# A change to a kernel

A Trainium2 kernel in raw Bass. Each change is traced through the code before it is run; then its result is given, and at the end why.

## The inputs

From the reference program:

~~~python
D_MODEL = 1024
BATCH = 1
SEQ = 256
DEPTH = 2
N_A_LAYERS = DEPTH // 2
N_B_LAYERS = DEPTH - N_A_LAYERS
NSA_HEADS = 16
NSA_HEAD_DIM = D_MODEL // NSA_HEADS
NSA_KV_GROUPS = 2
NSA_HEADS_PER_GROUP = NSA_HEADS // NSA_KV_GROUPS
NSA_KV_WIDTH = NSA_KV_GROUPS * NSA_HEAD_DIM
NSA_GATE_WIDTH = 3 * NSA_HEADS
NSA_IN_WIDTH = D_MODEL + 6 * NSA_KV_WIDTH + NSA_GATE_WIDTH
CMP_BLOCK = 32
CMP_STRIDE = 16
CMP_MLP_HIDDEN = 128
SLC_BLOCK = 64
SLC_TOPK = 16
WINDOW = 512
NSA_Q_BLOCK = 64
FORCE_BONUS = 1000.0
DIFF_HEADS = 8
DIFF_HEAD_DIM = D_MODEL // (2 * DIFF_HEADS)
DIFF_V_DIM = 2 * DIFF_HEAD_DIM
DIFF_Q_BLOCK = 128
ROPE_THETA = 500000.0
ROPE_FRACTION = 4
D_FF = 2816
DEEPNORM_ALPHA = (2 * DEPTH) ** 0.25
DEEPNORM_BETA = (8 * DEPTH) ** -0.25
NORM_EPS = 1e-5
NEG = -1e30
kernel_name = 'yoco_nsa_diffattn_macaron_deepnorm'
~~~

The reference program's inputs, by name, type and shape:

~~~text
x: float32 [1, 256, 1024]
ffn1_w_gate: float32 [2, 1024, 2816]
ffn1_w_up: float32 [2, 1024, 2816]
ffn1_w_down: float32 [2, 2816, 1024]
ffn2_w_gate: float32 [2, 1024, 2816]
ffn2_w_up: float32 [2, 1024, 2816]
ffn2_w_down: float32 [2, 2816, 1024]
ln_g: float32 [2, 3, 1024]
ln_b: float32 [2, 3, 1024]
a_w_in: float32 [1, 1024, 1840]
a_cmp_pos_k: float32 [1, 32, 64]
a_cmp_w1_k: float32 [1, 2048, 128]
a_cmp_b1_k: float32 [1, 128]
a_cmp_w2_k: float32 [1, 128, 64]
a_cmp_pos_v: float32 [1, 32, 64]
a_cmp_w1_v: float32 [1, 2048, 128]
a_cmp_b1_v: float32 [1, 128]
a_cmp_w2_v: float32 [1, 128, 64]
a_w_out: float32 [1, 1024, 1024]
b_w_kv_shared: float32 [1024, 2048]
b_w_q: float32 [1, 1024, 1024]
b_lambda_q1: float32 [1, 64]
b_lambda_k1: float32 [1, 64]
b_lambda_q2: float32 [1, 64]
b_lambda_k2: float32 [1, 64]
b_subln_g: float32 [1, 128]
b_w_out: float32 [1, 1024, 1024]
~~~

## The kernel

This version passes the check below. Parts that the changes do not touch are left out, as marked.

~~~python
from contextlib import ExitStack
import concourse.bass as bass
from concourse import mybir
F32 = mybir.dt.float32
F32R = mybir.dt.float32r
BF16 = mybir.dt.bfloat16
ALU = mybir.AluOpType
ACT = mybir.ActivationFunctionType
AX = mybir.AxisListType
P = 128
SEQ, D, FF, DEPTH = 256, 1024, 2816, 2
TOKS = SEQ // P
KT = D // P
FT = FF // P
NSA_HEADS, NSA_GROUPS, DH = 16, 2, 64
CMP_BLOCK, CMP_STRIDE, HID = 32, 16, 128
# ... lines 17 to 19 left out
ROT = DH // 4
KV_COLS = 6 * NSA_GROUPS * DH + 3 * NSA_HEADS
# ... lines 22 to 44 left out
    for tok in range(TOKS):
# ... lines 46 to 55 left out
DIFF_NORM_STEP = {0: 6, 1: 8, 2: 12}
OUT_HIGH_STEPS = {8: (0,), 9: (1, 2), 10: (3,), 11: (4, 5), 12: (6,), 13: (7,)}
OUT_LOW_STEPS = {9: (0,), 10: (1, 2), 11: (3,), 12: (4, 5), 13: (6,), 14: (7,)}
# ... lines 59 to 65 stand in the diff
             6: ((("qr", 1, 2),), (("qr", 1, 3),))}
DIFF_QUERY_STEPS = {0: (4, 5), 1: (6,), 2: (7,)}
def job_steps(jobs):
# ... lines 69 to 78 left out
def count_events():
    unit, fill, turn = {}, {}, []
# ... lines 81 to 85 left out
    for stage in STAGES:
        groups = ("first", "down") if stage.startswith("ffn") else range(2) if stage in ("nsa_in", "kv") else range(1)
        for g in groups:
            for tok in range(TOKS):
                fill[stage, g, tok] = e
# ... lines 91 to 106 stand in the diff
                if tr:
                    turn.append(("p", "nsa", i - 2))
                if i in PCT_STEPS:
                    turn.append(("pc", PCT_STEPS.index(i)))
                for part in LATE_PARTS["nsa"].get(i, ()):
                    turn.append(("qr", "nsa", 1, part))
                if i in TILE0_DONE["nsa"]:
                    turn.append(("x", "nsa_o", 0, TILE0_DONE["nsa"].index(i)))
            pair("x", "nsa_o", 1)
        if stage == "diff_q":
            turn.extend([(name, "diff", tok, part) for name, tok, part in DIFF_EARLY])
            for i, _, tr, pv in job_steps(DIFF_JOBS):
                first, second = DIFF_LATE.get(i, ((), ()))
                turn.extend([(name, "diff", tok, part) for name, tok, part in first])
                if tr:
                    turn.append(("p", "diff", i - 2))
                turn.extend([(name, "diff", tok, part) for name, tok, part in second])
                if i in TILE0_DONE["diff"]:
                    turn.append(("x", "diff_o", 0, TILE0_DONE["diff"].index(i)))
            pair("x", "diff_o", 1)
        if stage in NORM_OF and stage != "ffn3":
# ... lines 128 to 134 stand in the diff
        in_stage = 4 if g == "first" else UNITS_FFN
    else:
# ... lines 137 to 151 left out
def build_program(nc, x_in, x_turned, const, squares_in, w_gate_up, w_downs, ln_g, ln_b, w_in, w_out_a,
                  cmp_pos, cmp_w1, cmp_b1, cmp_w2, w_kv, w_q, lambdas, subln_g, w_out_b, out):
    with ExitStack() as ctx:
        def sb(name, shape, dt=F32, scope=ctx):
            return scope.enter_context(nc.sbuf_tensor(name, shape, dt))
        def sem(name):
            return ctx.enter_context(nc.semaphore(name))
# ... lines 159 to 164 left out
        xt_hi, xt_lo = xt[:, 0], xt[:, 1]
# ... lines 166 to 169 left out
        id_r = sb("id_r", [P, P + DH], F32R)
# ... lines 171 to 174 left out
        w2_sb = sb("w2_sb", [P, 2, DH])
        w2k2 = sb("w2k2", [P, 2, DH])
        lam_in = sb("lam_in", [P, 4, DH])
# ... lines 178 to 191 left out
        with late:
            k_nat = sb("k_nat", [P, TOKS, D], scope=late)
# ... lines 194 to 202 left out
        nsa = ExitStack()
        with nsa:
            kv_a = sb("kv_a", [P, TOKS, KV_COLS], scope=nsa)
            nq = sb("nq", [P, TOKS, D], scope=nsa)
            nqs = sb("nqs", [P, NSA_HEADS, SEQ], F32R, nsa)
            nks = sb("nks", [P, 2, 2, NSA_GROUPS, SEQ], F32R, nsa)
            blk = sb("blk", [P, 2, CMP_BLOCK // 2, NSA_GROUPS * N_CMP], scope=nsa)
            w1v = sb("w1v", [P, CMP_BLOCK // 2, HID], scope=nsa)
# ... lines 211 to 213 left out
            vcb = sb("vcb", [P, NSA_GROUPS, 8, DH], scope=nsa)
# ... lines 215 to 219 left out
        lam_pr = y[:, 0, 0:2 * DH].rearrange("p (a d) -> p a d", d=DH)
# ... lines 221 to 223 left out
        dq = k_nat
        nqt = y[:].rearrange("p t (k s) -> p (t k) s", s=SEQ)
# ... lines 226 to 239 stand in the diff
        acc = ctx.enter_context(nc.psum_tensor("acc", [P, 4, 512], F32))
        trb = ctx.enter_context(nc.psum_tensor("trb", [P, 2, 512], F32))
        aux = ctx.enter_context(nc.psum_tensor("aux", [P, 2, 512], F32))
        half_gate, half_up = [aux[:]], [acc[:, 0:2]]
        full_gate, full_up = [trb[:], acc[:, 0:2]], [aux[:], acc[:, 2:4]]
# ... lines 245 to 276 left out
        tr_full = sem("tr_full")
        tr_hi = sem("tr_hi")
        tr_free = [sem(f"tr_free{bank}") for bank in range(2)]
        beside_hi = sem("beside_hi")
        beside_ready = sem("beside_ready")
# ... lines 282 to 288 left out
        rope_done = sem("rope_done")
# ... lines 290 to 292 left out
        cmp_ready = sem("cmp_ready")
# ... lines 294 to 316 left out
        swap = id_r[:, DH:DH + P]
# ... lines 318 to 334 left out
        def _(sp):
# ... lines 336 to 343 left out
            def load_ffn(stage):
# ... lines 345 to 355 left out
                def first_group():
                    def turned(part):
# ... lines 358 to 407 left out
        def _(pool):
# ... lines 409 to 419 left out
            def load_norm(k):
                if k:
                    pool.wait_ge(x_ready, 2 * k)
                if k in (1, 4):
                    kind, jobs = ("nsa", NSA_JOBS) if k == 1 else ("diff", DIFF_JOBS)
                    pool.wait_ge(tr_full, TURN_OF["p", kind, len(jobs) - 1] + 1)
# ... lines 426 to 443 left out
            def split_unit(n, quarters=range(4)):
# ... lines 445 to 447 left out
                for q in quarters:
                    part = slice(q * k * c // 4, (q + 1) * k * c // 4)
                    hi = w_hi[:, slot, part]
# ... lines 451 to 467 left out
            pool.dma_start(w1v[:], cmp_w1[1].rearrange("(l p) h -> p l h", p=P)).then_inc(w1_in, 16)
            for tok in range(TOKS):
# ... lines 470 to 472 left out
                ins.then_inc(rope_done, 1)
                pool.wait_ge(rope_done, tok + 1)
            for tok in range(TOKS):
                pool.wait_ge(acc_free, FILL_OF["nsa_in", 1, tok] + 1)
                pool.wait_ge(tr_full, TURN_OF["q", tok, 1] + 1)
                if tok:
                    pool.wait_ge(rope_done, 3)
                rotate(heads_of(nq, tok, 0, 16), tok, 16).then_inc(rope_done, 1)
# ... lines 481 to 485 left out
            for tok in range(TOKS):
                pool.wait_ge(acc_free, FILL_OF["kv", 0, tok] + 1)
                if tok:
                    pool.wait_ge(rope_done, 5)
                rotate(heads_of(k_nat, tok, 0, 16), tok, 16).then_inc(rope_done, 1)
            load_norm(3)
            inverse_root(3)
            def rotate_queries(tok, half):
# ... lines 494 to 497 left out
                pool.wait_ge(rope_done, 6 + 2 * tok + half)
                rotate(heads_of(dq, tok, half * 512, 8), tok, 8).then_inc(rope_done, 1)
            def swap_keys(tok):
                for half in range(2):
                    for part in (2 * half, 2 * half + 1):
                        t = TURN_OF["kr", "diff", tok, part]
                        pool.wait_ge(tr_free[t % 2], t // 2 + 1)
                    at = slice(8 * half, 8 * half + 8), slice(tok * P, (tok + 1) * P)
                    for to, of in ((0, DH), (DH, 0)):
                        pool.dma_start(dks[to:to + DH, 1, at[0], at[1]], dks[of:of + DH, 0, at[0], at[1]]).then_inc(
# ... lines 508 to 525 left out
        def _(act):
            def split_unit(n, slot, in_count, used):
# ... lines 528 to 531 left out
                act.activation(w_hi[:, slot, 0:k * c], raw[:, slot, 0:k * c], ACT.Copy).then_inc(hi_ready, 1)
# ... lines 533 to 535 left out
            def high_part(name, dst):
                act.wait_ge(tr_full, TURN_OF[name] + 1)
                turned = trb[:, TURN_OF[name] % 2].rearrange("p (k c) -> p k c", c=P)
                if name[1] == "diff_o":
                    act.activation(dst, turned, ACT.Copy, scale=sub_g[:, 0:1]).then_inc(tr_hi, 1)
                else:
                    act.activation(dst, turned, ACT.Copy).then_inc(tr_hi, 1)
            def copy_turned(name, dst):
                t = TURN_OF[name]
                act.wait_ge(tr_full, t + 1)
                act.activation(dst, trb[:, t % 2].rearrange("p (k c) -> p k c", c=P), ACT.Copy).then_inc(
                    tr_free[t % 2], 1)
# ... lines 548 to 554 stand in the diff
                        ins = act.activation(dst[:, 2 * m:2 * m + 2], src[:, m], ACT.Copy)
                else:
                    ins = act.activation(dst, src, ACT.Copy)
                ins.then_inc(beside_hi, 1)
# ... lines 559 to 565 left out
            def ffn_stage(stage, pending):
# ... lines 567 to 574 left out
                def wide_high(parts, count, kt):
                    for part in range(parts):
                        act.wait_ge(wide_gated, count + part)
                        act.activation(ht_hi[:, bass.ds(kt + 2 * part, 2), :],
                                       h_nat[:, part].rearrange("p (k s) -> p k s", s=SEQ), ACT.Copy).then_inc(wide_hi, 1)
# ... lines 580 to 613 left out
            def exps(kind, jobs, i, base):
# ... lines 615 to 618 left out
                if i >= 3:
                    act.wait_ge(tr_full, TURN_OF["p", kind, i - 3] + 1)
# ... lines 621 to 629 left out
            def copy_p(kind, j):
                copy_turned(("p", kind, j), turned_probs[:, j % 2].rearrange("p (k c) -> p k c", c=P))
            def copy_joined(j):
                t = TURN_OF["p", "diff", j]
                act.wait_ge(tr_full, t + 1)
                act.activation(turned_probs[:, j % 2, 0:2 * P], trb[:, t % 2, 0:2 * P], ACT.Copy).then_inc(
                    tr_free[t % 2], 1)
# ... lines 637 to 643 left out
            def split_parts(n, parts):
# ... lines 645 to 647 left out
                for q in parts:
                    part = slice(q * k * c // 4, (q + 1) * k * c // 4)
                    act.activation(w_hi[:, slot, part], raw[:, slot, part], ACT.Copy).then_inc(
                        out_hi, 1)
            def split_piece(j, k):
                part = slice(k * 512, (k + 1) * 512)
                act.wait_ge(piece_in[j][k], 16)
                act.activation(w_hi[:, j, part], raw[:, j, part], ACT.Copy).then_inc(piece_hi, 1)
            def turned_high(part):
                kts = slice(2 * part, 2 * part + 2)
                act.wait_ge(turned_in[part], 16)
                act.activation(xt_hi[:, kts], x_raw[:, kts], ACT.Copy).then_inc(turned_hi, 1)
# ... lines 660 to 669 left out
            def duplicate(tok):
                act.wait_ge(acc_free, FILL_OF["nsa_in", 0, tok] + 1)
                for j, c in enumerate((KC, VC)):
                    src = kv_a[:, tok, c:c + 2 * DH].rearrange("p (g d) -> p g d", d=DH).unsqueeze(2)
                    ins = act.activation(y[:, tok, j * 256:(j + 1) * 256].rearrange("p (g r d) -> p g r d", g=2, r=2),
                                         bc(src, P, 2, 2, DH), ACT.Copy)
# ... lines 676 to 680 left out
            for k in range(2):
                split_beside(k)
            act.wait_ge(small_in, 80)
            for b in range(2):
                act.wait_ge(hid_full, b + 1)
                act.activation(hid[:, b, :], aux[:, b, 0:2 * N_CMP], ACT.Gelu_apprx_tanh,
# ... lines 687 to 701 stand in the diff
            compressed_exp(0)
            for i, sc, tr, pv in job_steps(NSA_JOBS):
                if tr:
                    copy_p("nsa", i - 2)
                for part in LATE_PARTS["nsa"].get(i, ()):
                    copy_heads(("qr", "nsa"), 1, part, nqs)
                if sc:
                    exps("nsa", NSA_JOBS, i, 0)
# ... lines 710 to 716 stand in the diff
            n0 = UNIT_OF["nsa_out"]
            deviations("nsa_out", 0)
# ... lines 719 to 723 left out
            n0 = UNIT_OF["kv"]
            x_high("ffn1", 1)
# ... lines 726 to 732 stand in the diff
            act.activation(lam[:, 0:2], lam[:, 0:2], ACT.Exp).then_inc(lam_exp, 1)
            def copy_keys_or_queries(name, tok, part):
                copy_heads((name, "diff"), tok, part, {"kr": dks[:, 0], "qr": dqs}[name])
# ... lines 736 to 748 stand in the diff
                    copy_keys_or_queries(name, tok, part)
                if sc:
                    exps("diff", DIFF_JOBS, i, len(NSA_JOBS))
                if tr:
                    copy_joined(i - 2)
# ... lines 754 to 760 stand in the diff
                    squares_of(DIFF_JOBS[pv][0])
            x_high("diff_o", 1)
# ... lines 763 to 772 left out
        def _(dve):
# ... lines 774 to 778 left out
            def split_unit(n, slot, ready):
                dve.wait_ge(hi_ready, ready)
                k, c = unit_shape(n)
                dve.tensor_tensor(w_lo[:, slot, 0:k * c], raw[:, slot, 0:k * c],
                                  w_hi[:, slot, 0:k * c].bitcast(F32), ALU.subtract).then_inc(lo_ready, 1)
# ... lines 784 to 786 left out
            def low_part(name, hi, lo):
                t = TURN_OF[name]
                dve.wait_ge(tr_hi, SPLIT_OF[name] + 1)
                turned = trb[:, t % 2].rearrange("p (k c) -> p k c", c=P)
                if name[1] == "diff_o":
                    dve.scalar_tensor_tensor(lo, turned, sub_g[:, 0:1], hi.bitcast(F32), ALU.mult,
                                             ALU.subtract).then_inc(tr_free[t % 2], 1)
                else:
                    dve.tensor_tensor(lo, turned, hi.bitcast(F32), ALU.subtract).then_inc(tr_free[t % 2], 1)
            def x_low(of, tok, parts=range(2)):
                for part in parts:
                    at = slice(4 * part, 4 * part + 4), slice(tok * P, (tok + 1) * P)
                    low_part(("x", of, tok, part), xt_hi[:, at[0], at[1]], xt_lo[:, at[0], at[1]])
            def split_beside(k):
                dve.wait_ge(beside_hi, k + 1)
                hi, lo, src = beside[k][:, :, 0, :], beside[k][:, :, 1, :], rotated[k]
                if len(src.shape) == 4:
                    for m in range(2):
                        ins = dve.tensor_tensor(lo[:, 2 * m:2 * m + 2], src[:, m],
                                                hi[:, 2 * m:2 * m + 2].bitcast(F32), ALU.subtract)
                else:
                    ins = dve.tensor_tensor(lo, src, hi.bitcast(F32), ALU.subtract)
                ins.then_inc(beside_ready, 1)
            def copy_turned(name, dst, k=4):
                t = TURN_OF[name]
                dve.wait_ge(tr_full, t + 1)
                dve.tensor_copy(dst, trb[:, t % 2].rearrange("p (k c) -> p k c", k=k)).then_inc(tr_free[t % 2], 1)
            def norm(stage, tok, meanwhile=None):
# ... lines 815 to 827 left out
                link(dve.scalar_tensor_tensor(x[:, tok, :], y[:, tok, :], total[:, tok, 1:2], norm_gb[:, 0, :],
                                              ALU.subtract, ALU.mult))
# ... lines 830 to 834 left out
            def ffn_stage(stage, pending):
# ... lines 836 to 841 left out
                def summed(to, pairs, done):
                    for part, banks in enumerate(pairs):
                        dve.tensor_reduce(to[:, part].rearrange("p (b s) -> p b s", s=SEQ),
                                          banks.rearrange("p b (a s) -> p b s a", a=2), AX.X, ALU.add).then_inc(done, 1)
                def wide_gates(pairs, used):
# ... lines 847 to 858 left out
                def wide_low(parts, count, kt):
                    for part in range(parts):
                        dve.wait_ge(wide_hi, count + part)
                        dve.tensor_tensor(ht_lo[:, bass.ds(kt + 2 * part, 2), :],
                                          h_nat[:, part].rearrange("p (k s) -> p k s", s=SEQ),
                                          ht_hi[:, bass.ds(kt + 2 * part, 2), :].bitcast(F32),
                                          ALU.subtract).then_inc(wide_done, 1)
# ... lines 866 to 878 left out
                for tok in range(TOKS):
                    at = slice(0, 4), slice(tok * P, (tok + 1) * P)
# ... lines 881 to 907 left out
            def last_norm():
# ... lines 909 to 925 left out
                for cols in halves:
                    ins = dve.scalar_tensor_tensor(y[:, tok, cols], y[:, tok, cols], mean_var[:, tok, 0:1],
                                                   norm_gb[:, 0, cols], ALU.subtract, ALU.mult)
# ... lines 929 to 946 left out
            def split_piece(j, k):
                part = slice(k * 512, (k + 1) * 512)
                dve.wait_ge(piece_hi, 4 * j + k + 1)
                dve.tensor_tensor(w_lo[:, j, part], raw[:, j, part], w_hi[:, j, part].bitcast(F32),
                                  ALU.subtract).then_inc(piece_lo, 1)
            def turned_low(part):
                kts = slice(2 * part, 2 * part + 2)
                dve.wait_ge(turned_hi, part + 1)
                dve.tensor_tensor(xt_lo[:, kts], x_raw[:, kts], xt_hi[:, kts].bitcast(F32), ALU.subtract)
            dve.memset(diag_bf[:], 1.0).then_inc(warm_ready, 1)
            for j in range(4):
# ... lines 958 to 963 left out
                if j == 2:
# ... lines 965 to 967 left out
                    dve.tensor_copy(id_r[:, P:P + DH], squares[:, 0:DH]).then_inc(masks_ready, 1)
# ... lines 969 to 984 left out
            for b in range(2):
                if b:
                    for k in range(2):
                        split_beside(k)
                t = TURN_OF["kc", b]
                dve.wait_ge(tr_full, t + 1)
                for g in range(NSA_GROUPS):
                    for r in range(2):
                        rr = slice(r * DH, (r + 1) * DH)
                        lanes = trb[rr, t % 2, g * SEQ:(g + 1) * SEQ].rearrange("p (c l r) -> p c l r", l=8, r=2)
                        for a in range(2):
                            ins = dve.tensor_tensor(
                                blk[rr, b, 8 * a:8 * a + 8, g * N_CMP:(g + 1) * N_CMP],
                                lanes[:, a:a + N_CMP, :, r].rearrange("p c l -> p l c"),
                                bc(pos_sb[rr, b, 8 * a:8 * a + 8].unsqueeze(2), DH, 8, N_CMP), ALU.add)
                ins.then_inc(tr_free[t % 2], 1)
            def queries_out(tok):
                filled(dve, "nsa_in", 1, tok)
                dve.tensor_scalar(nq[:, tok, :], acc[:, 2 * tok:2 * tok + 2].rearrange("p a c -> p (a c)"),
                                  DH ** -0.5, None, ALU.mult).then_inc(acc_free, 1)
# ... lines 1005 to 1010 stand in the diff
            for g in range(NSA_GROUPS):
# ... lines 1012 to 1017 stand in the diff
                ins = dve.tensor_copy(kcb[rr, :, r, 0:N_CMP],
                                      aux[rr, 0, 64:64 + 2 * N_CMP].rearrange("p (g c) -> p g c", g=2))
            ins.then_inc(cmp_ready, 1)
            dve.wait_ge(cmp_full, 2)
            heads8 = cst[:, C_HEAD:C_HEAD + 8].unsqueeze(2)
            for g in range(NSA_GROUPS):
# ... lines 1024 to 1030 stand in the diff
            dve.reciprocal(gates, gates)
            queries_out(1)
            def compressed_shift(tok):
# ... lines 1034 to 1038 left out
                dve.tensor_tensor(cs[:, tok], cs[:, tok], bc(cmax[:, tok, :].unsqueeze(2), P, NSA_HEADS, 16),
                                  ALU.subtract).then_inc(cs_shifted, 1)
            def copy_compressed(tok):
                t = TURN_OF["pc", tok]
                dve.wait_ge(tr_full, t + 1)
                dve.tensor_copy(pct[:, 2 * tok:2 * tok + 2], trb[:, t % 2, 0:2 * P].rearrange("p (k c) -> p k c", k=2)).then_inc(
                    tr_free[t % 2], 1)
# ... lines 1046 to 1051 left out
            def mix_views(turn):
                tok, g = NSA_TURNS[turn]
                o = nq[:, tok, g * 8 * DH:(g * 8 + 8) * DH].rearrange("p (h d) -> p h d", d=DH)
                return [o] + [b.rearrange("p (h d) -> p h d", d=DH) for b in branch]
# ... lines 1056 to 1060 left out
            def nsa_mix(turn):
                tok, g = NSA_TURNS[turn]
                h0 = g * 8
                heads = slice(h0, h0 + 8)
# ... lines 1065 to 1071 left out
                for j, (to, (bank, f)) in enumerate(zip(dst, parts)):
# ... lines 1073 to 1076 left out
                    ins = dve.tensor_tensor(to, bank.rearrange("p (h d) -> p h d", d=DH),
                                            bc(f.unsqueeze(2), P, 8, DH), ALU.mult)
# ... lines 1079 to 1082 left out
            for i, sc, tr, pv in job_steps(NSA_JOBS):
# ... lines 1084 to 1088 left out
                    nsa_add(NSA_JOBS[pv - 1][0])
                if i == 0:
                    copy_queries(1)
# ... lines 1092 to 1098 stand in the diff
                    nsa_mix(NSA_JOBS[pv][0])
                if i in TILE0_DONE["nsa"]:
                    x_low("nsa_o", 0, [TILE0_DONE["nsa"].index(i)])
# ... lines 1102 to 1107 left out
            for tok in range(TOKS):
                filled(dve, "kv", 0, tok)
                dve.tensor_copy(k_nat[:, tok, :], acc[:, 2 * tok:2 * tok + 2].rearrange("p a c -> p (a c)")).then_inc(
# ... lines 1111 to 1119 left out
            def copy_heads(name, tok, part):
                dst = {"kr": dks[:, 0], "qr": dqs}[name]
                copy_turned((name, "diff", tok, part), dst[:, 4 * part:4 * part + 4, tok * P:(tok + 1) * P])
            def diff_queries_out(tok, half):
                if half == 1:
                    filled(dve, "diff_q", 0, tok)
                elif tok == 0:
# ... lines 1127 to 1133 stand in the diff
                slot, (k, c) = n % SLOTS, unit_shape(n)
                for q in parts:
                    part = slice(q * k * c // 4, (q + 1) * k * c // 4)
                    dve.wait_ge(out_hi, 4 * (n - n0 - 4) + q + 1)
                    if q == 3:
                        dve.wait_ge(lo_ready, n)
                    ins = dve.tensor_tensor(w_lo[:, slot, part], raw[:, slot, part], w_hi[:, slot, part].bitcast(F32),
# ... lines 1141 to 1153 stand in the diff
            dve.tensor_scalar(lam[:, 3:4], lam[:, 2:3], LAMBDA_INIT, None, ALU.subtract)
# ... lines 1155 to 1170 stand in the diff
                width = P * (tok + 1)
                hs = slice(heads[0], heads[-1] + 1)
# ... lines 1173 to 1176 left out
                for k, h in enumerate(heads):
# ... lines 1178 to 1194 left out
            for i, sc, tr, pv in job_steps(DIFF_JOBS):
# ... lines 1196 to 1201 left out
                if i and i - 1 < len(DIFF_JOBS):
                    join_maps(i - 1)
# ... lines 1204 to 1210 stand in the diff
                    if i == DIFF_NORM_STEP[turn]:
                        diff_norm(turn)
# ... lines 1213 to 1222 left out
        def _(pe):
            def three(out_ap, s_hi, s_lo, hi, lo, first, last):
                pe.matmul(out_ap, s_hi, hi, start=first, stop=False)
                pe.matmul(out_ap, s_hi, lo, start=False, stop=False)
                return pe.matmul(out_ap, s_lo, hi, start=False, stop=last)
            def columns_unit(n, j, tok, inner=None):
                hi, lo = weights(w_hi, n), weights(w_lo, n)
                cols = hi.shape[2]
                for k in range(4):
                    if inner and k in inner:
                        inner[k]()
                    kt = 4 * (j % 2) + k
                    ins = three(acc[:, 2 * tok + j // 2, 0:cols], xt_hi[:, kt, tok * P:(tok + 1) * P],
                                xt_lo[:, kt, tok * P:(tok + 1) * P], hi[:, k, :], lo[:, k, :], kt == 0, kt == KT - 1)
                return ins
            def rows_unit(s_hi, s_lo, tiles):
                def emit(n, j, tok, halves=range(2)):
                    hi, lo = weights(w_hi, n), weights(w_lo, n)
                    for k in range(2):
                        kt = 2 * j + k
                        sh, sl = (s[:, kt, tok * P:(tok + 1) * P] for s in (s_hi, s_lo))
                        for c in halves:
                            cols = slice(c * 512, (c + 1) * 512)
                            ins = three(acc[:, 2 * tok + c], sh, sl, hi[:, k, cols], lo[:, k, cols], kt == 0,
# ... lines 1247 to 1249 left out
            def run_units(tok, n0, js, emit, ready=None, between=None, inner=None):
                for pos, j in enumerate(js):
# ... lines 1252 to 1256 left out
                    ins = emit(n, j, tok, inner[pos]) if inner and pos in inner else emit(n, j, tok)
# ... lines 1258 to 1260 left out
            def turn_blocks(t, bank, blocks, wait):
                if wait is not None:
                    pe.wait_ge(tr_free[bank], wait)
                for j, b in enumerate(blocks):
                    ins = pe.transpose(trb[:, bank, j * P:(j + 1) * P], b, ident)
                ins.then_inc(tr_full, 1)
            def turn(name, blocks):
                t = TURN_OF[name]
                turn_blocks(t, t % 2, blocks, t // 2 if t >= 2 else None)
# ... lines 1270 to 1275 left out
            def copied(*name):
                t = TURN_OF[name]
                pe.wait_ge(tr_free[t % 2], t // 2 + 1)
# ... lines 1279 to 1284 left out
            def group(tok, e, n0, js, emit, between=None, operand=None, inner=None):
                open_acc(e)
                between = dict(between or {})
                if operand is not None:
                    copied(*operand, 0)
                    second = 1 if emit is columns_unit else 2
                    then = between.get(second)
                    between[second] = lambda: (then and then(), copied(*operand, 1))
                finish(tok, run_units(tok, n0, js, emit, between=between, inner=inner))
            def wide_unit(n, half, banks, second_banks=None):
                hi, lo = weights(w_hi, n), weights(w_lo, n)
                for b, bank in enumerate(banks):
# ... lines 1297 to 1305 left out
            def first_groups(n0, e0):
                for j in range(4):
                    if j == 3:
                        pe.wait_ge(masks_ready, 2)
                    hi, lo = weights(w_hi, n0 + j), weights(w_lo, n0 + j)
# ... lines 1311 to 1385 left out
            def last_quarters(n, j):
                hi, lo = weights(w_hi, n), weights(w_lo, n)
# ... lines 1388 to 1398 left out
            def nsa_out_stage():
                n0, e = UNIT_OF["nsa_out"], FILL_OF["nsa_out", 0, 0]
                emit = rows_unit(xt_hi, xt_lo, KT)
                def turn_o():
                    pe.wait_ge(turn_mixed, len(NSA_TURNS))
                    turn_wide(("x", "nsa_o", 1), nq[:, 1, :])
# ... lines 1405 to 1409 left out
            def scores(jobs, i, bank, q_t, key_t):
# ... lines 1411 to 1415 left out
                for k, (h, m) in enumerate(maps):
# ... lines 1417 to 1427 left out
            def values(kind, jobs, j, v_of, width, first, per_turn):
# ... lines 1429 to 1431 left out
                copied("p", kind, j)
# ... lines 1433 to 1453 left out
            def turn_kr(m):
                pe.wait_ge(beside_ready, 2)
                turn(("kr", m), [beside[tok][:, 2 * m + g].rearrange("p s d -> p (s d)").bitcast(F32)
                                 for g in range(NSA_GROUPS) for tok in range(TOKS)])
            def swap_halves(name, of, src):
                t = TURN_OF[name]
                copied(*of)
                pe.wait_ge(tr_free[t % 2], t // 2)
                pe.matmul(trb[:, t % 2], swap, src, start=True, stop=True).then_inc(tr_full, 1)
            def hidden(b, k, of):
                if k == 0:
                    copied("kc", b)
                    pe.wait_ge(w1_in, 32)
                w = w1k if b == 0 else w1v[:]
                pairs = CMP_BLOCK // 2
                for pair in range(k * pairs // of, (k + 1) * pairs // of):
                    ins = pe.matmul(aux[:, b, 0:2 * N_CMP], w[:, pair, :], blk[:, b, pair, :], start=(pair == 0),
                                    stop=(pair == pairs - 1))
                if k == of - 1:
                    ins.then_inc(hid_full, 1)
            def second_layer():
                pe.wait_ge(hid_ready, 1)
                pe.matmul(aux[:, 0, 64:64 + 2 * N_CMP], w2k2[:].rearrange("p r d -> p (r d)"), hid[:, 0, :],
                          start=True, stop=True).then_inc(cmp_full, 1)
                pe.wait_ge(cmp_ready, 1)
                for g in range(NSA_GROUPS):
                    ins = pe.matmul(aux[:, 1, 64 + g * DH:64 + (g + 1) * DH],
                                    hid_rep[:, g].rearrange("p h c -> p (h c)"), w2_sb[:, 1, :], start=True, stop=True)
                ins.then_inc(cmp_full, 1)
            def turn_q(tok):
                pe.wait_ge(acc_free, FILL_OF["nsa_in", 1, tok] + 1)
                turn_wide(("q", tok), nq[:, tok, :])
            def turn_heads(name, tok, part, k):
# ... lines 1487 to 1499 stand in the diff
                    ins.then_inc(cs_full, 1)
            e = FILL_OF["nsa_in", 0, 0]
            group(0, e, n0, range(4), columns_unit, None, ("x", "ffn0", 0), {3: {2: lambda: turn_x("ffn0", 1)}})
            group(1, e + 1, n0, range(4), columns_unit, None, ("x", "ffn0", 1))
            group(0, e + 2, n0 + 4, range(4), columns_unit, {2: lambda: turn_kc(0), 3: lambda: turn_kc(1)},
# ... lines 1505 to 1517 stand in the diff
                    pe.wait_ge(cmp_read, turn_no)
                else:
                    pe.wait_ge(cs_copied, 2)
                if g == 0:
                    copied("pc", tok)
                pe.matmul(aux[:, 1], pct[:, 2 * tok + g, :], vcb[:, g].rearrange("p h d -> p (h d)"), start=True,
                          stop=True).then_inc(cmp_out, 1)
                if turn_no:
                    pe.wait_ge(turn_read, turn_no)
# ... lines 1527 to 1534 stand in the diff
                    pe.wait_ge(exp_done, i - 2)
                both_maps(i)
            def both_maps(i):
# ... lines 1538 to 1541 left out
                for k, h in enumerate(heads):
                    both = bank[:, 2 * k * P:2 * (k + 1) * P] if tok == 0 else bank
                    both = both.rearrange("p (m c) -> p m c", m=2)
                    for part in range(2):
                        ins = pe.matmul(both, nqs[:, h, tok * P:(tok + 1) * P],
                                        nks[:, part, :, h // 8, 0:P * (tok + 1)], start=(tok == 1 and part == 0),
# ... lines 1548 to 1551 left out
            for i, sc, tr, pv in job_steps(NSA_JOBS):
                if i == 0:
                    for m in range(2):
                        copied("ks", m)
# ... lines 1556 to 1561 left out
                if i in SECOND_COMPRESSED:
                    compressed_scores(1, SECOND_COMPRESSED[i])
                if tr:
                    turn_p("nsa", i - 2, 0)
                if i in PCT_STEPS:
                    tok = PCT_STEPS.index(i)
# ... lines 1568 to 1574 stand in the diff
                    values("nsa", NSA_JOBS, pv,
                           lambda h, m, kb: kv_a[:, kb, (VS, VW)[m] + (h // 8) * DH:(VS, VW)[m] + (h // 8 + 1) * DH],
                           DH, nsa_first, 8)
                if i in TILE0_DONE["nsa"]:
                    half = TILE0_DONE["nsa"].index(i)
                    pe.wait_ge(turn_mixed, half + 1)
                    turn_wide(("x", "nsa_o", 0), nq[:, 0, :], [half])
# ... lines 1582 to 1585 left out
            group(1, e + 1, n0, range(4), columns_unit, None, ("x", "ffn1", 1))
            group(0, e + 2, n0 + 4, range(4), columns_unit)
            group(1, e + 3, n0 + 4, range(4), columns_unit)
# ... lines 1589 to 1595 stand in the diff
            def query_piece(kt):
                n = n0 + 2 + kt // 4
                ins = three(acc[:, 3], xt_hi[:, kt, P:2 * P], xt_lo[:, kt, P:2 * P], weights(w_hi, n)[:, kt % 4],
# ... lines 1599 to 1603 left out
            copied("x", "ffn2", 0, 0)
            run_units(0, n0, (0,), columns_unit)
            copied("x", "ffn2", 0, 1)
            run_units(0, n0, (1,), columns_unit).then_inc(half_query_full, 1)
            finish(0, run_units(0, n0, (2, 3), columns_unit, inner={1: {2: lambda: turn_x("ffn2", 1)}}))
            open_acc(e + 1)
            copied("x", "ffn2", 1, 0)
            run_units(1, n0, (0,), columns_unit, inner={0: {1: early[0], 3: early[1]}})
            copied("x", "ffn2", 1, 1)
            run_units(1, n0, (1,), columns_unit, inner={0: {k: early[2 + k] for k in range(4)}})
# ... lines 1614 to 1621 left out
            def diff_values(j):
# ... lines 1623 to 1629 left out
                copied("p", "diff", j)
# ... lines 1631 to 1639 left out
            def diff_out_piece(kt):
# ... lines 1641 to 1643 left out
                if kt % 4 == 0:
                    copied("x", "diff_o", 0, kt // 4)
                pe.wait_ge(lo_ready, n + 1)
                for c in range(2):
                    cols = slice(c * 512, (c + 1) * 512)
                    ins = three(acc[:, c], xt_hi[:, kt, 0:P], xt_lo[:, kt, 0:P], weights(w_hi, n)[:, kt % 2, cols],
# ... lines 1650 to 1652 left out
            for i, sc, tr, pv in job_steps(DIFF_JOBS):
                if i in (0, 2, 4, 8):
                    tok, half = i // 4 > 0, int(i in (2, 8))
                    for m in range(2):
                        copied("qr", "diff", int(tok), 2 * half + m)
# ... lines 1658 to 1700 left out
    half = ROT // 2
    inv = np.float32(500000.0) ** (-np.arange(half, dtype=np.float32) * np.float32(2.0) / np.float32(ROT))
    ang = np.arange(SEQ, dtype=np.float32)[:, None] * inv[None, :].astype(np.float32)
    for tok in range(TOKS):
# ... lines 1705 to 1759 left out
~~~

## The check

Each version is built for the chip and then run in the instruction-level simulator with its race detector on. The run must end, and the outputs must be finite and agree with the reference within bounds. A version can fail by a data race, a semaphore race, a deadlock, NaN or inf, wrong values, a read of memory that it has not written, or a refusal by the build. The simulator fills memory that was never written with NaN and refuses most reads of bytes that still belong to an earlier tile. The race detector takes semaphore waits and drains, with what follows from them, as order. Queue order serves between TensorE's matmuls and transposes, except in the row-tile case below; on another engine it does not order a compute instruction's write after an earlier compute instruction's read, whatever the distance. It also counts as data races, when nothing orders them, two engines on one PSUM bank and 32-partition quadrant, reads included; two matmuls from different row tiles of one tiling mode into one bank and quadrant; and two Pool instructions in which different Q7 cores both read or both write the same 16 partitions, the cores being counted from each operand's start partition. A wait on an engine's compute instruction covers its earlier compute instructions. Most reads of SBUF or PSUM bytes last written under another tensor's name are refused, padding included.

## Change 1, to the kernel above

~~~diff
--- before.py
+++ after.py
@@ -59,7 +59,7 @@
 DIFF_OUT_STEPS = {9: (0,), 10: (1,), 11: (2,), 12: (3,), 13: (4,)}
 PCT_STEPS = (3, 7)
 COMPRESSED_SHARE_STEPS = (2, 13)
-SECOND_COMPRESSED = {2: range(0, 3), 3: range(3, 6), 4: range(6, 8)}
+SECOND_COMPRESSED = {2: range(0, 2), 3: range(2, 4), 4: range(4, 8)}
 LATE_PARTS = {"nsa": {6: (0,), 9: (1,), 11: (2,), 13: (3,)}}
 DIFF_EARLY = [("kr", tok, part) for tok in range(TOKS) for part in range(4)] + [("qr", 0, 0), ("qr", 0, 1)]
 DIFF_LATE = {0: ((("qr", 0, 2),), (("qr", 0, 3),)), 2: ((("qr", 1, 0),), (("qr", 1, 1),)),
@@ -91,16 +91,15 @@
                 e += 1
     def pair(*name):
         turn.extend([(*name, 0), (*name, 1)])
-    def four(*name):
-        turn.extend([(*name, part) for part in range(4)])
     for stage in STAGES:
         if stage.startswith("ffn"):
             pair("h", stage)
         if stage == "nsa_in":
             turn.extend([("kc", 0), ("kc", 1)])
             pair("q", 0)
-            turn.extend([("kr", 0), ("kr", 1), ("ks", 0), ("ks", 1)])
-            four("qr", "nsa", 0)
+            turn.extend([("kr", 0), ("kr", 1)])
+            pair("qr", "nsa", 0)
+            turn.extend([("ks", 0), ("ks", 1)])
             for i, _, tr, pv in job_steps(NSA_JOBS):
                 if i == 0:
                     pair("q", 1)
@@ -128,7 +127,7 @@
             for tok in range(TOKS):
                 pair("x", stage, tok)
     return unit, fill, {name: i for i, name in enumerate(turn)}, {
-        name: i for i, name in enumerate([t for t in turn if t[0] in "xh"])}
+        name: i for i, name in enumerate([t for t in turn if t[0] in "xh" or t[:3] == ("qr", "nsa", 0)])}
 UNIT_OF, FILL_OF, TURN_OF, SPLIT_OF = count_events()
 def units_through(stage, g):
     if stage.startswith("ffn"):
@@ -226,14 +225,18 @@
         def flat(t):
             return t[:].rearrange("p a b -> p (a b)")
         beside = [v[:, a:a + 2 * DH * h].rearrange("p (h s d) -> p h s d", s=2, d=DH) for v, a, h in (
-            (flat(nqs), 0, 4), (flat(nqs), 2048, 4), (flat(w1v).bitcast(F32R), 0, 16), (flat(xt_lo), 0, 16),
+            (flat(nqs), 0, 4), (flat(nqs), 2048, 4), (flat(xt_lo), 0, 16),
             (flat(dqs), 0, 16), (flat(dqs), 2048, 16), (flat(y).bitcast(F32R), 0, 8), (flat(y).bitcast(F32R), 1024, 8))] + [
                 v[:, :, 0:P].rearrange("p h (s d) -> p h s d", s=2) for v in (xt_lo, xt_hi)]
         rotated = [kv_a[:, tok, KS:KS + 512].rearrange("p (m g d) -> p m g d", m=2, d=DH)[:, :, 0:2, :]
                    for tok in range(TOKS)] + [v[:, tok, :].rearrange("p (h d) -> p h d", d=DH)
-                                              for v in (nq, k_nat) for tok in range(TOKS)] + [
+                                              for v, tok in ((nq, 1), (k_nat, 0), (k_nat, 1))] + [
                        dq[:, tok, half * 512:(half + 1) * 512].rearrange("p (h d) -> p h d", d=DH)
                        for tok in range(TOKS) for half in range(2)]
+        def stacked(part):
+            at = [slice(8 * part + r, 8 * part + 8, 2) for r in range(2)]
+            top, low = slice(0, DH), slice(DH, P)
+            return [(top, nqs[top, at[0], 0:P], nqs[low, at[0], 0:P]), (low, nqs[low, at[1], 0:P], nqs[top, at[1], 0:P])]
         x_raw = k_nat[:].rearrange("p t (k s) -> p (t k) s", s=SEQ)
         turned_probs = y[:, 0, :].rearrange("p (a c) -> p a c", a=2)
         branch = [y[:, 1, 0:512], y[:, 1, 512:1024]]
@@ -548,7 +551,7 @@
             def copy_heads(name, tok, part, dst):
                 copy_turned((*name, tok, part), dst[:, 4 * part:4 * part + 4, tok * P:(tok + 1) * P])
             def split_beside(k):
-                act.wait_ge(rope_done, k + 1)
+                act.wait_ge(rope_done, k + 1 if k < 2 else k + 2)
                 dst, src = beside[k][:, :, 0, :], rotated[k]
                 if len(src.shape) == 4:
                     for m in range(2):
@@ -687,15 +690,21 @@
                                bias=b1_sb[:, b:b + 1]).then_inc(hid_ready, 1)
             for j in range(2):
                 copy_turned(("kr", j), nks[:, 0, j].rearrange("p g (t c) -> p (g t) c", c=P))
-            split_beside(2)
-            for j in range(2):
-                copy_turned(("ks", j), nks[:, 1, j].rearrange("p g (t c) -> p (g t) c", c=P))
+            def queries_high(part):
+                t = TURN_OF["qr", "nsa", 0, part]
+                act.wait_ge(tr_full, t + 1)
+                turned = trb[:, t % 2].rearrange("p (k c) -> p k c", c=P)
+                for at, hi, lo in stacked(part):
+                    ins = act.activation(hi, turned[at], ACT.Copy)
+                ins.then_inc(tr_hi, 1)
+            for part in range(2):
+                queries_high(part)
             act.wait_ge(acc_free, FILL_OF["nsa_in", 0, 1] + 1)
             for tok in range(TOKS):
                 ins = act.activation(gate[:, tok, :], kv_a[:, tok, GT:GT + 48], ACT.Exp, scale=-1.0)
             ins.then_inc(gate_exp, 1)
-            for part in range(4):
-                copy_heads(("qr", "nsa"), 0, part, nqs)
+            for j in range(2):
+                copy_turned(("ks", j), nks[:, 1, j].rearrange("p g (t c) -> p (g t) c", c=P))
             def compressed_exp(tok):
                 act.wait_ge(cs_shifted, tok + 1)
                 act.activation(cs[:, tok], cs[:, tok], ACT.Exp).then_inc(cexp_done, 1)
@@ -710,7 +719,7 @@
                 if i == 5:
                     compressed_exp(1)
                 if i == 3:
-                    split_beside(3)
+                    split_beside(2)
                 if i in TILE0_DONE["nsa"]:
                     x_high("nsa_o", 0, [TILE0_DONE["nsa"].index(i)])
             x_high("nsa_o", 1)
@@ -726,7 +735,7 @@
             split_units(n0 + 4, n0 + 12)
             ffn_stage("ffn2", lambda: None)
             n0 = UNIT_OF["diff_q"]
-            for k in range(4, 6):
+            for k in range(3, 5):
                 split_beside(k)
             x_high("ffn2", 1)
             act.wait_ge(lam_sum, 1)
@@ -736,13 +745,13 @@
             copy_keys_or_queries("kr", 0, 0)
             split_parts(n0 + 4, (0, 1))
             copy_keys_or_queries("kr", 0, 2)
-            split_beside(6)
+            split_beside(5)
             copy_keys_or_queries("kr", 1, 0)
             split_parts(n0 + 4, (2, 3))
             copy_keys_or_queries("kr", 1, 2)
+            split_beside(6)
+            copy_keys_or_queries("qr", 0, 0)
             split_beside(7)
-            copy_keys_or_queries("qr", 0, 0)
-            split_beside(8)
             split_parts(n0 + 5, range(4))
             for i, sc, tr, pv in job_steps(DIFF_JOBS):
                 for name, tok, part in DIFF_LATE.get(i, ((), ()))[0]:
@@ -754,7 +763,7 @@
                 if i in TILE0_DONE["diff"]:
                     x_high("diff_o", 0, [TILE0_DONE["diff"].index(i)])
                 if i == 3:
-                    split_beside(9)
+                    split_beside(8)
                 for q in OUT_HIGH_STEPS.get(i, ()):
                     split_parts(n0 + 6 + q // 4, (q % 4,))
                 if pv >= 0 and DIFF_JOBS[pv][3]:
@@ -1005,6 +1014,13 @@
             def copy_queries(tok):
                 for part in range(2):
                     copy_turned(("q", tok, part), nqt[:, 4 * part:4 * part + 4, tok * P:(tok + 1) * P])
+            def queries_low(part):
+                t = TURN_OF["qr", "nsa", 0, part]
+                dve.wait_ge(tr_hi, SPLIT_OF["qr", "nsa", 0, part] + 1)
+                turned = trb[:, t % 2].rearrange("p (k c) -> p k c", c=P)
+                for at, hi, lo in stacked(part):
+                    ins = dve.tensor_tensor(lo, turned[at], hi.bitcast(F32), ALU.subtract)
+                ins.then_inc(tr_free[t % 2], 1)
             queries_out(0)
             copy_queries(0)
             dve.wait_ge(hid_ready, 2)
@@ -1012,6 +1028,8 @@
                 ins = dve.tensor_copy(hid_rep[:, g, :, 0:N_CMP],
                                       bc(hid[:, 1:2, g * N_CMP:(g + 1) * N_CMP], P, 8, N_CMP))
             ins.then_inc(cmp_ready, 1)
+            for part in range(2):
+                queries_low(part)
             dve.wait_ge(cmp_full, 1)
             for r in range(2):
                 rr = slice(r * DH, (r + 1) * DH)
@@ -1024,7 +1042,6 @@
                 ins = dve.tensor_tensor(vcb[:, g], bc(aux[:, 1, 64 + g * DH:64 + (g + 1) * DH].unsqueeze(1), P, 8, DH),
                                         bc(heads8, P, 8, DH), ALU.mult)
             ins.then_inc(cmp_ready, 1)
-            split_beside(2)
             dve.wait_ge(gate_exp, 1)
             gates = gate[:].rearrange("p t c -> p (t c)")
             link(dve.tensor_scalar(gates, gates, 1.0, None, ALU.add))
@@ -1092,7 +1109,7 @@
                 if i in COMPRESSED_SHARE_STEPS:
                     compressed_share(COMPRESSED_SHARE_STEPS.index(i))
                 if i == 4:
-                    split_beside(3)
+                    split_beside(2)
                 if i == 5:
                     compressed_shift(1)
                 if pv >= 0 and NSA_JOBS[pv][3]:
@@ -1127,7 +1144,7 @@
                     dve.wait_ge(half_query_full, 1)
                 else:
                     dve.wait_ge(unit_used, n0 + 2)
-                dve.wait_ge(beside_ready, 5 + tok)
+                dve.wait_ge(beside_ready, 4 + tok)
                 dve.tensor_scalar(dq[:, tok, half * 512:(half + 1) * 512], acc[:, 2 * tok + half], DH ** -0.5, None,
                                   ALU.mult).then_inc(acc_free if half else half_query_out, 1)
             def split_parts(n, parts):
@@ -1141,13 +1158,13 @@
                                             ALU.subtract)
                 if q == 3:
                     ins.then_inc(lo_ready, 1)
-            split_beside(4)
+            split_beside(3)
             diff_queries_out(0, 0)
             x_low("ffn2", 1)
             link(dve.tensor_tensor(lam_pr, lam_in[:, 0:4:2, :], lam_in[:, 1:4:2, :], ALU.mult))
             dve.tensor_reduce(lam[:, 0:2], lam_pr, AX.X, ALU.add).then_inc(lam_sum, 1)
             diff_queries_out(0, 1)
-            split_beside(5)
+            split_beside(4)
             copy_heads("kr", 0, 1)
             dve.wait_ge(lam_exp, 1)
             link(dve.tensor_tensor(lam[:, 2:3], lam[:, 1:2], lam[:, 0:1], ALU.subtract))
@@ -1155,16 +1172,16 @@
             dve.tensor_scalar(sub_g[:], sub_g[:], 1.0 - LAMBDA_INIT, None, ALU.mult)
             split_parts(n0 + 4, (0,))
             copy_heads("kr", 0, 3)
-            split_beside(6)
+            split_beside(5)
             split_parts(n0 + 4, (1,))
             copy_heads("kr", 1, 1)
             diff_queries_out(1, 0)
             split_parts(n0 + 4, (2,))
             copy_heads("kr", 1, 3)
-            split_beside(7)
+            split_beside(6)
             split_parts(n0 + 4, (3,))
             copy_heads("qr", 0, 1)
-            split_beside(8)
+            split_beside(7)
             split_parts(n0 + 5, (0,))
             def join_maps(i):
                 _, tok, heads, _ = DIFF_JOBS[i]
@@ -1204,7 +1221,7 @@
                 for name, tok, part in DIFF_LATE.get(i, ((), ()))[1]:
                     copy_heads(name, tok, part)
                 if i == 5:
-                    split_beside(9)
+                    split_beside(8)
                 if i == 2:
                     diff_queries_out(1, 1)
                 for turn in range(len(DIFF_TURNS) - 1):
@@ -1487,13 +1504,15 @@
                 pe.wait_ge(beside_ready, k + 1)
                 turn((*name, tok, part), [beside[k][:, 4 * part + j].rearrange("p s d -> p (s d)").bitcast(F32)
                                           for j in range(4)])
+            def turn_queries(half):
+                pe.wait_ge(rope_done, 3)
+                turn(("qr", "nsa", 0, half), [nq[:, 0, half * 512 + j * P:half * 512 + (j + 1) * P] for j in range(4)])
             def compressed_scores(tok, pairs=range(NSA_HEADS // 2)):
-                if pairs[0] == 0:
-                    for part in range(2):
-                        copied("q", tok, part)
-                    if tok == 0:
-                        pe.wait_ge(cmp_ready, 3)
+                if pairs[0] == 0 and tok == 0:
+                    pe.wait_ge(cmp_ready, 3)
                 for pair in pairs:
+                    if pair % 4 == 0:
+                        copied("q", tok, pair // 4)
                     ins = pe.matmul(aux[:, tok, pair * 32:(pair + 1) * 32], nqt[:, pair, tok * P:(tok + 1) * P],
                                     kcb[:, pair // 4].rearrange("p r c -> p (r c)"), start=True, stop=True)
                 if pairs[-1] == NSA_HEADS // 2 - 1:
@@ -1505,13 +1524,12 @@
                   inner={3: {k: lambda k=k: hidden(0, k, 4) for k in range(4)}})
             group(1, e + 3, n0 + 4, range(4), columns_unit,
                   {1: lambda: turn_q(0), 2: lambda: (turn_kr(0), turn_kr(1)),
-                   3: lambda: (second_layer(), *(swap_halves(("ks", m), ("kr", m),
-                                                             nks[:, 0, m].rearrange("p g t -> p (g t)"))
-                                                 for m in range(2)))},
-                  inner={j: {k: lambda j=j, k=k: hidden(1, 4 * j + k, 8) for k in range(4)} for j in range(2)})
+                   3: second_layer},
+                  inner={**{j: {k: lambda j=j, k=k: hidden(1, 4 * j + k, 8) for k in range(4)} for j in range(2)},
+                         2: {2 + half: lambda half=half: turn_queries(half) for half in range(2)},
+                         3: {1 + m: lambda m=m: swap_halves(("ks", m), ("kr", m), nks[:, 0, m].rearrange("p g t -> p (g t)"))
+                             for m in range(2)}})
             compressed_scores(0)
-            for part in range(4):
-                turn_heads(("qr", "nsa"), 0, part, 2)
             def nsa_first(turn_no):
                 tok, g = NSA_TURNS[turn_no]
                 if turn_no:
@@ -1527,8 +1545,8 @@
             pe.wait_ge(masks_ready, 2)
             pe.wait_ge(acc_free, e + 3)
             def nsa_scores(i):
-                if i < 8 and i % 2 == 0:
-                    copied("qr", "nsa", 0, i // 2)
+                if i in (0, 4):
+                    copied("qr", "nsa", 0, i // 4)
                 if 8 <= i < 24 and i % 4 == 0:
                     copied("qr", "nsa", 1, i // 4 - 2)
                 if i >= 3:
@@ -1568,7 +1586,7 @@
                     pe.wait_ge(cexp_done, tok + 1)
                     turn(("pc", tok), [cs[:, tok, 8 * g:8 * g + 8].rearrange("p h c -> p (h c)") for g in range(NSA_GROUPS)])
                 for part in LATE_PARTS["nsa"].get(i, ()):
-                    turn_heads(("qr", "nsa"), 1, part, 3)
+                    turn_heads(("qr", "nsa"), 1, part, 2)
                 if ends_turn_at(NSA_JOBS, pv - 1) and i + 1 < len(NSA_JOBS):
                     nsa_scores(i + 1)
                 if pv >= 0:
@@ -1589,7 +1607,7 @@
             ffn_stage("ffn2", lambda: None, ("x", "ffn1"), True)
             n0, e = UNIT_OF["diff_q"], FILL_OF["diff_q", 0, 0]
             def diff_turn(name, tok, part):
-                k, at = (4 + tok, part) if name == "kr" else (6 + 2 * tok + part // 2, part % 2)
+                k, at = (3 + tok, part) if name == "kr" else (5 + 2 * tok + part // 2, part % 2)
                 pe.wait_ge(beside_ready, k + 1)
                 turn((name, "diff", tok, part), [beside[k][:, 4 * at + j].rearrange("p s d -> p (s d)").bitcast(F32)
                                                  for j in range(4)])
~~~

### Trace

1. Hunks in order.
- SECOND_COMPRESSED: ranges become 0-1, 2-3, 4-7 at steps 2, 3, 4 (reads `nqt`, writes `aux` bank 1).
- Turn order: q0 pair, kr0, kr1, two ("qr","nsa",0) turns, ks0, ks1; `four` is removed (`trb`, `tr_full`, `tr_free`).
- SPLIT_OF also counts the two qr turns (`tr_hi`).
- `beside`/`rotated` lose the w1v and nq-tok-0 entries; `stacked` is new (`nqs`).
- `split_beside` waits for k+2 once k >= 2 (`rope_done`).
- ACT: `queries_high` before the gates, ks copies after them; later beside numbers shift down by one.
- DVE: `queries_low` before `cmp_full`; `split_beside(2)` for token 0 is removed; numbers shift; `beside_ready` is 4 + tok.
- PE: `turn_queries` and the swaps move into `inner`; `compressed_scores` waits per four pairs; `nsa_scores` waits at i = 0 and 4; k values shift.

2. Does `compressed_scores(1)` still read `nqt` before it is overwritten? `nqt` places pairs 0-3 in y[:,0] and 4-7 in y[:,1], 256 columns each. `turned_probs[:, 0]` is y[:,0,0:512], pairs 0-1; `turned_probs[:, 1]` is pairs 2-3. At i = 2 PE issues pairs 0-1, then `turn_p("nsa", 0, 0)`; ACT's `copy_p` waits for that turn's `tr_full`. At i = 3 pairs 2-3 precede turn p1 likewise. The TensorE skill says matmuls complete in program order, so the turn covers them. Pairs 4-7 run at i = 4, and `cs_full` still rises at pair 7, before `compressed_shift(1)` at i = 5.

3. Are the query copies still waited for? `copied("q", tok, pair // 4)` fires at pairs 0 and 4, and part 0 holds pairs 0-3. For token 1 the part-1 wait moves from i = 2 to i = 4, where pair 4 is first read. ACT's p0 and p1 writes lie in part 0's bytes only; PE's `copied("q",1,0)` precedes turn p0, so they follow DVE's writes. The `cmp_ready` 3 wait stays for token 0.

4. Does PE's turn order match the list? `between[pos]` has to run before unit pos, since it carries the operand wait for kt 4-7. In `group(1, e + 3)`: q0 before unit 1, kr0/kr1 before unit 2, qr0/qr1 at unit 2 k = 2, 3, `second_layer` before unit 3, ks0/ks1 at unit 3 k = 1, 2. With kr0 = T: qr = T+2, T+3 and ks = T+4, T+5. The q1 pair follows at i = 0. Banks alternate, and two fewer turns keep parity for all later names.

5. Can this stretch deadlock?
- PE at unit 2 waits `rope_done` 3. Pool's two rotate loops are printed back to back; token 0 of the second needs `acc_free` for group e+2 (DVE `queries_out(0)`) and `tr_full` for q0, turned before unit 1. Both come first.
- qr0 needs kr0's bank freed: ACT copies kr right after its two Gelu instructions, which need `hid_full` 2, reached in unit 1.
- ACT `queries_high` needs only the qr turns.
- DVE does `hid_rep`, raises `cmp_ready` to 1, then `queries_low`. PE's `second_layer` wants `cmp_ready` 1, already raised.
- ks0 needs qr0's bank freed by `queries_low(0)`, and ks1 needs qr1's. DVE reaches `cmp_full` 1 afterwards; PE raised it without needing these.
No cycle is present.

6. `tr_hi`: previous increments are the h and x turns of ffn0; x ffn0 token 1 must be split before group e+1, so ACT has done it. Then qr0, qr1, then nsa_o, in list order. `t[:3] == ("qr","nsa",0)` matches exactly the two new four-element names. `queries_high` increments once per part, at its second instruction, and `queries_low` frees the bank once, also at its second.

7. Is the layout in `nqs` right? Turning nq columns half*512 + j*128 puts head 8*half+2j in partitions 0-63 and the next head in 64-127. `stacked(0)`: slice(0,8,2) gives heads 0,2,4,6, slice(1,8,2) gives 1,3,5,7; part 1 gives 8-14 and 9-15. Even heads get hi on top and lo below; odd heads get hi below and lo on top. Every shape is [64, 4, 128]. Scores sum `nks` part 0 (hi|lo) and part 1 (swapped halves), giving all four hi/lo products either way, so a reversed stack is harmless. All 16 heads and 128 partitions of token 0 are written.

8. Is a shift from partitions 0-63 to 64-127 legal? DVE reads `turned[at]` in PSUM and hi in SBUF, both starting at the same partition, and only the output starts elsewhere. The VectorE skill's two-input hazard concerns two SBUF tensor inputs in different quadrants; here only one is in SBUF. The same skill models an output quadrant change merely as holding an instruction. 64 lanes starting at 0 or 64 fit, and the 4-byte elements are aligned. ACT does not shift at all.

9. WAR on `nqs`: beside[0] and beside[1] occupy flat 0:512 and 2048:2560 there, that is heads 0-1 and 8-9. DVE's splits raise `beside_ready`; PE turns kr; the qr turn's `tr_full` comes later; ACT writes hi after it; `tr_hi` then orders DVE's lo writes after DVE's own old reads, without relying on queue order. Score matmuls wait `copied("qr","nsa",0,0)`, raised by DVE after ACT's write, covering both.

10. WAR on nq[:,0]: removing `split_beside(2)` also removed its `rope_done` and `beside_ready` waits. Pool's rotation is now ordered before PE's turn by `pe.wait_ge(rope_done, 3)`. DVE's later `nsa_mix` writes into nq[:,0] follow its `tr_hi` waits, which follow ACT's `tr_full` waits on the turns. That closes both Pool's write and PE's read.

11. PSUM: ACT reads a qr bank, signals, then DVE reads it, and PE rewrites only after `tr_free`. The inner turns touch `trb`, while the open accumulation is in `acc` banks 2-3. `nsa_scores` waits at i = 0 and 4: the old pace of four heads per two jobs makes eight heads four jobs, so jobs 0-3 use part 0.

12. Renumbering. k = 2 (nq 1) waits `rope_done` 4; k = 3, 4 wait 5, 6; k = 5..8 wait 7..10, as 6..9 did. ACT's order is 2; 3, 4; 5; 6; 7; 8 and DVE's is the same. `turn_heads` uses k = 2; `diff_turn` uses 3 + tok and 5 + 2*tok + part//2, matching `rotated`. `diff_queries_out` waits 4 + tok, i.e. `split_beside(3 + tok)` complete before dq overwrites k_nat. w1v now has no overwriter here.

13. The moved ks copies: ACT waits `acc_free` for nsa_in group 0 token 1, long met, then copies; PE waits `copied("ks", m)` at i = 0. DVE's `gate_exp` wait comes after `queries_low`, and ACT's exp needs nothing from DVE past `acc_free`.

14. Weighing: no fault follows from printed lines. Unseen helpers (`open_acc`, `turn_wide`, the ffn waits on `trb`) could hold a literal count, but nothing printed shows one. The riskiest new access is the cross-half write of lo into `nqs` over the old beside bytes, closed by `dve.wait_ge(tr_hi, SPLIT_OF["qr", "nsa", 0, part] + 1)`. The forecast is a pass.

Verdict before the run: it passes the check (chance of passing: 87 in 100).

### Result

The version passed the check. It also gave the right result on a Trainium2 chip.

## Why change 1 passed

A near version failed with a data race:

~~~text
RaceCondition: Single-core race (core 0)
WRITE(y) without proper synchronization with prior op READ(y) which is PE instruction #1302, but this WRITE is only synchronized with PE instructions through #1296.
Prior Instruction I-4015 :  PE Matmult wait:S[tr_free1]>=9 out=[dt.float32@aux_set+512:[[1024, 128], [1, 32]]] in=[dt.float32@kcb_set:[[64, 128], [1, 32]], dt.float32@y_set+128:[[2048, 128], [1, 128]]] start_tensor_calc=True stop_tensor_calc=True tile_size=(128, 128) tile_position=(0, 0) 
[cut]
~~~

From that version to this one:

~~~diff
--- before.py
+++ after.py
@@ -60,5 +60,5 @@
 PCT_STEPS = (3, 7)
 COMPRESSED_SHARE_STEPS = (2, 13)
-SECOND_COMPRESSED = {3: range(0, 4), 4: range(4, 8)}
+SECOND_COMPRESSED = {2: range(0, 2), 3: range(2, 4), 4: range(4, 8)}
 LATE_PARTS = {"nsa": {6: (0,), 9: (1,), 11: (2,), 13: (3,)}}
 DIFF_EARLY = [("kr", tok, part) for tok in range(TOKS) for part in range(4)] + [("qr", 0, 0), ("qr", 0, 1)]
@@ -1509,10 +1509,9 @@
                 turn(("qr", "nsa", 0, half), [nq[:, 0, half * 512 + j * P:half * 512 + (j + 1) * P] for j in range(4)])
             def compressed_scores(tok, pairs=range(NSA_HEADS // 2)):
-                if pairs[0] == 0:
-                    for part in range(2):
-                        copied("q", tok, part)
-                    if tok == 0:
-                        pe.wait_ge(cmp_ready, 3)
+                if pairs[0] == 0 and tok == 0:
+                    pe.wait_ge(cmp_ready, 3)
                 for pair in pairs:
+                    if pair % 4 == 0:
+                        copied("q", tok, pair // 4)
                     ins = pe.matmul(aux[:, tok, pair * 32:(pair + 1) * 32], nqt[:, pair, tok * P:(tok + 1) * P],
                                     kcb[:, pair // 4].rearrange("p r c -> p (r c)"), start=True, stop=True)
~~~

The order holds most narrowly where `compressed_scores(1)` shares `y` with the turned probabilities. `nqt` puts 256 columns per pair in `y`, so pairs 0 and 1 of token 1 lie in columns 0 to 511 of `y[:,0]`. These are the bytes of `turned_probs[:, 0]`. At i = 2 PE turns p0, and ACT's `copy_p` then writes there once that turn's `tr_full` is met.

`SECOND_COMPRESSED = {2: range(0, 2), 3: range(2, 4), 4: range(4, 8)}` issues pairs 0 and 1 at i = 2 ahead of `turn_p("nsa", i - 2, 0)`, and pairs 2 and 3 ahead of p1. ACT's wait on the later turn therefore covers the reads.

The near version had `{3: range(0, 4), 4: range(4, 8)}`. Its read of `y_set+128` into `aux_set+512` is pair 0 of token 1, PE #1302, while the write is ordered only through #1296. The writer is not named; it is likely ACT's copy of p0, since turn p0 then came before pair 0.

The rule is the stated check's: a wait on an engine's compute instruction covers its earlier compute instructions, not later ones. The Trainium skill adds that matmuls complete in program order.

The trace in hindsight. The forecast was right. Step 2 decided it: it put pairs 0-1 in `turned_probs[:, 0]`, pairs 2-3 in the second half, and each ahead of its turn, which is what the near version broke for pairs 0 and 1. Recounts of the turn order, `tr_hi` order, head layout and beside numbers agree with the code. The pass settles the doubt in step 14 about literal counts in unseen helpers. Steps 4 and 5 infer the place of `between` from the operand waits, as the body of `run_units` is partly left out. One gap: pairs 4-7 share `y[:,1]` with `branch`, which step 2 did not test against `nsa_mix`.

To carry over. When matmuls that read a reused buffer are moved between pipeline steps, map each slice to the buffer that overwrites it and check that its last read is issued before the PE instruction whose semaphore releases the writer.
